# Two-layer trunk: feed-forward, pool-convolution and spatial-gating stages over 256 tokens

A Trainium2 kernel in raw Bass, and a series of changes to it. Each change is traced through the code, then its result is given.

The kernel runs six stages (four feed-forward, `mix0` and `mix1`) and a final norm, with weights streamed as 154 numbered slabs. The sync engine loads each slab into one of three parts of `raw`; the scalar engine copies it rounded into `w_hi`, the vector engine subtracts to give `w_lo`, and both are rings of six slots. The tensor engine forms each product with a slab from three matmuls on the high and low parts and raises `slab_used` once per slab. In a feed-forward step `gate` writes `sgh[:, 0]`, `product` writes `sgh[:, 1]`, and `product_hi` and `product_lo` split that into `act_hi` and `act_lo`. Explicit semaphores with running counts order the engines, and the `Fori` loops use counts that advance per pass.

## The inputs

The reference program's inputs, by name, type and shape:

~~~text
x: float32 [1, 256, 1024]
ffn1_norm: float32 [2, 1024]
ffn1_w_in: float32 [2, 1024, 5632]
ffn1_w_out: float32 [2, 2816, 1024]
mix_norm: float32 [2, 1024]
ffn2_norm: float32 [2, 1024]
ffn2_w_in: float32 [2, 1024, 5632]
ffn2_w_out: float32 [2, 2816, 1024]
ab_w_in: float32 [1, 1024, 1536]
pool_w: float32 [1, 4, 128, 128]
pool_b: float32 [1, 4, 128]
pool_scale: float32 [1, 512]
conv_w: float32 [1, 31, 512]
conv_b: float32 [1, 512]
conv_ln_g: float32 [1, 512]
conv_ln_b: float32 [1, 512]
ab_w_out: float32 [1, 1024, 1024]
sgu_w_in: float32 [1, 1024, 2048]
sgu_ln_g: float32 [1, 1024]
sgu_ln_b: float32 [1, 1024]
sgu_w: float32 [1, 8, 128, 128]
sgu_b: float32 [1, 8, 128]
sgu_w_out: float32 [1, 1024, 1024]
final_norm: float32 [1024]
~~~

## The kernel

This version passes the check below. Parts that the changes do not touch are left out, as marked.

~~~python
from contextlib import ExitStack
import concourse.bass as bass
from concourse import mybir
ALU = mybir.AluOpType
ACT = mybir.ActivationFunctionType
F32 = mybir.dt.float32
F32R = mybir.dt.float32r
I32 = mybir.dt.int32
P = 128
EPS = 1e-6
POOL_WINDOWS = (2, 4, 8, 16)
SLAB = 2048
WIDTH = 256
RAW = 3
RING = 6
def at(count, per, i):
    return count if i is None else i * per + count
def hybrid_trunk(nc, x, ffn1_norm, ffn1_w_in, ffn1_w_out, mix_norm, ffn2_norm, ffn2_w_in, ffn2_w_out,
                 ab_w_in, pool_w, pool_b, pool_scale, conv_w, conv_b, conv_ln_g, conv_ln_b, ab_w_out,
                 sgu_w_in, sgu_ln_g, sgu_ln_b, sgu_w, sgu_b, sgu_w_out, final_norm, out):
    _, T, D = x.shape
    TT = T // P
    KD = D // P
    FF = ffn1_w_out.shape[1]
    STEPS = FF // WIDTH
    POOL_CH = pool_scale.shape[1]
    CONV_CH = conv_b.shape[1]
    TAPS = conv_w.shape[1]
    CT = CONV_CH // P
    G = len(POOL_WINDOWS)
    HEADS = sgu_w.shape[1]
    HALF = D // 2
    assert TT == 2 and KD * WIDTH == SLAB and 2 * D == SLAB and STEPS == 11
    assert ffn1_norm.shape[0] == 2 and POOL_CH == G * P and CT == 4 and HEADS == 8 and G == 4
    FFN_SLABS, MIX0_SLABS, MIX1_SLABS = 3 * STEPS, 10, 12
    stages = [("ffn", ffn1_w_in[0], ffn1_w_out[0], ffn1_norm[0]), ("mix0", None, None, mix_norm[0]),
              ("ffn", ffn2_w_in[0], ffn2_w_out[0], ffn2_norm[0]),
              ("ffn", ffn1_w_in[1], ffn1_w_out[1], ffn1_norm[1]), ("mix1", None, None, mix_norm[1]),
              ("ffn", ffn2_w_in[1], ffn2_w_out[1], ffn2_norm[1])]
    gains = [s[3] for s in stages] + [final_norm]
    slabs_of = {"ffn": FFN_SLABS, "mix0": MIX0_SLABS, "mix1": MIX1_SLABS}
    banks_of = {"ffn": STEPS, "mix0": 3, "mix1": 4}
    base, fill0, ffn0 = [0], [0], [0]
    for kind, *_ in stages:
        base.append(base[-1] + slabs_of[kind])
        fill0.append(fill0[-1] + banks_of[kind])
        ffn0.append(ffn0[-1] + (STEPS if kind == "ffn" else 0))
    TOTAL = base[-1]
    order = []
    for k, (kind, *_) in enumerate(stages):
# ... lines 51 to 53 left out
        if kind == "mix1":
            order += [("spatial_w", 0), ("spatial_w", 1)] + [("spatial", j) for j in range(4)]
    small = {name: n for n, name in enumerate(order)}
    with ExitStack() as ctx:
        def sb(name, shape, dt=F32):
            return ctx.enter_context(nc.sbuf_tensor(name, shape, dt))
        def sem(name):
            return ctx.enter_context(nc.semaphore(name))
        raw = sb("raw", [P, RAW, SLAB])
        w_hi = sb("w_hi", [P, RING, SLAB], F32R)
        w_lo = sb("w_lo", [P, RING, SLAB], F32R)
# ... lines 65 to 86 left out
        ga = ctx.enter_context(nc.psum_tensor("ga", [P, 2, T], F32))
        ub = ctx.enter_context(nc.psum_tensor("ub", [P, 2, T], F32))
        acc = [[ctx.enter_context(nc.psum_tensor(f"acc{t}{h}", [P, HALF], F32)) for h in range(2)]
               for t in range(TT)]
        tp = [ctx.enter_context(nc.psum_tensor(f"tp{b}", [P, 512], F32)) for b in range(2)]
        PAD = 16
        LEAD = TAPS - 1
        PW = PAD + T
# ... lines 95 to 119 left out
        spatial_wT = scratch[:, 5120:5120 + HEADS * P].rearrange("p (h s) -> p h s", h=HEADS)
        spatial_w = sgh[:, :, :, :].rearrange("p a b t -> p (a b t)").rearrange("p (h s) -> p h s", h=HEADS)
        x_landed = sem("x_landed")
        gain_landed = [sem(f"gain_landed{i}") for i in range(2)]
        mix0_landed = sem("mix0_landed")
        mix1_landed = sem("mix1_landed")
        spatial_landed = sem("spatial_landed")
        raw_landed = [sem(f"raw_landed{i}") for i in range(RAW)]
        hi_split = sem("hi_split")
        lo_split = sem("lo_split")
        slab_used = sem("slab_used")
        first_out = sem("first_out")
        ga_free = sem("ga_free")
        ub_free = sem("ub_free")
        h_hi_done = sem("h_hi_done")
        h_done = sem("h_done")
        consts = sem("consts")
        corr_done = sem("corr_done")
        x_ready = sem("x_ready")
        ms_ready = sem("ms_ready")
        eps_ready = sem("eps_ready")
        rstd_ready = sem("rstd_ready")
        xs_ready = sem("xs_ready")
        small_full = sem("small_full")
        small_free = sem("small_free")
        xn_hi_ready = sem("xn_hi_ready")
        dve_step = sem("dve_step")
        cols_ready = sem("cols_ready")
        pooled_ready = sem("pooled_ready")
        mixed_ready = sem("mixed_ready")
        mix_hi = sem("mix_hi")
        mix_ready = sem("mix_ready")
        y_ready = sem("y_ready")
        yc_ready = sem("yc_ready")
        sq_ready = sem("sq_ready")
        diag_ready = sem("diag_ready")
        yn_ready = sem("yn_ready")
        post_ready = sem("post_ready")
        mask_ready = sem("mask_ready")
        v_ready = sem("v_ready")
        gu_ready = sem("gu_ready")
        gu_hi = sem("gu_hi")
        gu_done = sem("gu_done")
        out_landed = sem("out_landed")
        block = ctx.enter_context(nc.Block())
        @block.sync
        def _(sp):
            def load(n, src, i=None):
                if n >= RAW - 1:
                    sp.wait_ge(lo_split, at(n - RAW + 1, RING, i))
                sp.dma_start(raw[:, n % RAW, :].rearrange("p (c n) -> p c n", n=src.shape[-1]), src)\
                    .then_inc(raw_landed[n % RAW], 16)
            def gain_load(k):
                if k >= 2:
                    sp.wait_ge(xs_ready, 4 * (k - 1))
                sp.dma_start(gain[:, k % 2, :], gains[k].rearrange("(a d) -> a d", a=1).broadcast_to([P, D]))\
                    .then_inc(gain_landed[k % 2], 16)
            def in_view(w):
                return w.rearrange("(c p) n -> p c n", p=P)
            def out_view(w):
                return w.rearrange("(c p) n -> p c n", p=P)
            for t in range(TT):
                sp.dma_start(xres[:, t, :], x[0, t * P:(t + 1) * P, :]).then_inc(x_landed, 16)
                if t == 0:
                    gain_load(0)
            for k, (kind, w_in, w_out, _) in enumerate(stages):
                b = base[k]
                if kind == "ffn":
                    wi, wo = in_view(w_in), out_view(w_out)
                    load(b, wi[:, :, 0:WIDTH])
                    load(b + 1, wi[:, :, FF:FF + WIDTH])
                    if k == 0:
                        sp.dma_start(pw, pool_w[0].rearrange("g c d -> c g d")).then_inc(mix0_landed, 16)
                        sp.wait_ge(consts, 5)
                        sp.dma_start(tap_rows, conv_w[0]).then_inc(mix0_landed, 16)
                        rows = [pool_b[0], pool_scale[0].rearrange("(c p) -> c p", p=P),
                                conv_b[0].rearrange("(c p) -> c p", p=P),
                                conv_ln_g[0].rearrange("(c p) -> c p", p=P),
                                conv_ln_b[0].rearrange("(c p) -> c p", p=P)]
                        for r, src in enumerate(rows):
                            sp.dma_start(col_rows[r * CT:(r + 1) * CT, :], src).then_inc(mix0_landed, 16)
                    with sp.Fori(0, (STEPS - 3) // 2) as i:
                        for j in range(2):
                            n, s = b + 2 + 3 * j, 1 + j
                            load(n, wi[:, :, bass.ds(i * (2 * WIDTH) + s * WIDTH, WIDTH)], i)
                            load(n + 1, wi[:, :, bass.ds(i * (2 * WIDTH) + (FF + s * WIDTH), WIDTH)], i)
                            load(n + 2, wo[:, bass.ds(i * 4 + 2 * (s - 1), 2), :], i)
                    if k == 2:
                        sp.wait_ge(slab_used, base[2])
                        sp.dma_start(ln_g, sgu_ln_g[0].rearrange("(a d) -> a d", a=1).broadcast_to([P, D]))\
                            .then_inc(mix1_landed, 16)
                        sp.dma_start(ln_b, sgu_ln_b[0].rearrange("(a d) -> a d", a=1).broadcast_to([P, D]))\
                            .then_inc(mix1_landed, 16)
                        sp.dma_start(scratch[:, 4096:4096 + HEADS * P],
                                     sgu_b[0].rearrange("(a h) s -> a (h s)", a=1).broadcast_to([P, HEADS * P]))\
                            .then_inc(mix1_landed, 16)
                    n = b + 2 + 3 * (STEPS - 3)
                    for s in (STEPS - 2, STEPS - 1):
                        load(n, wi[:, :, s * WIDTH:(s + 1) * WIDTH])
                        load(n + 1, wi[:, :, FF + s * WIDTH:FF + (s + 1) * WIDTH])
                        n += 2
                    for s in range(STEPS - 3, STEPS):
                        load(n, wo[:, 2 * s:2 * s + 2, :])
                        n += 1
                elif kind == "mix0":
                    wi, wo = in_view(ab_w_in[0]), out_view(ab_w_out[0])
                    gate, a = POOL_CH + CONV_CH, POOL_CH
                    for j, c in enumerate((gate, a, 0, WIDTH, gate + WIDTH, a + WIDTH)):
                        load(b + j, wi[:, :, c:c + WIDTH])
                    for j in range(4):
                        load(b + 6 + j, wo[:, 2 * j:2 * j + 2, :])
                else:
                    wi, wo = in_view(sgu_w_in[0]), out_view(sgu_w_out[0])
                    for j in range(8):
                        c = (D + j * WIDTH) if j < 4 else (j - 4) * WIDTH
                        load(b + j, wi[:, :, c:c + WIDTH])
                    sp.wait_ge(slab_used, b)
                    sp.dma_start(spatial_w, sgu_w[0].rearrange("h s t -> s h t"))\
                        .then_inc(spatial_landed, 16)
                    for j in range(4):
                        load(b + 8 + j, wo[:, 2 * j:2 * j + 2, :])
                gain_load(k + 1)
            last = len(stages)
            for t in range(TT):
                for h in range(2):
                    sp.wait_ge(xs_ready, 4 * last + 2 * t + h + 1)
                    sp.dma_start(out[0, t * P:(t + 1) * P, h * HALF:(h + 1) * HALF],
                                 xs[:, t, h * HALF:(h + 1) * HALF]).then_inc(out_landed, 16)
            sp.wait_ge(out_landed, 16 * 2 * TT)
        @block.gpsimd
        def _(pool):
            pool.memset(minus_half[:, :], -0.5).then_inc(consts, 1)
            pool.memset(ident[:, :], 0.0).then_inc(consts, 1)
            pool.memset(ones[:, :], 1.0).then_inc(consts, 1)
            pool.memset(avg[:, :], 1.0 / CONV_CH).then_inc(consts, 1)
            pool.memset(scratch[:, 0:3 * G * PW + CT * (LEAD + T)], 0.0).then_inc(consts, 1)
            pool.wait_ge(consts, 5)
            pool.affine_select(out=ident[:, :], in_=ident[:, :], compare_op=ALU.not_equal, fill=1.0,
                               base=0, pattern=[[-1, P]], channel_multiplier=1).then_inc(consts, 1)
            pool.iota(cnt_i[:, :], pattern=[[1, 16]], base=1, channel_multiplier=0).then_inc(consts, 1)
            seen = 0
            def root(lo, hi):
                nonlocal seen
                seen += 1
                pool.wait_ge(eps_ready, seen)
                pool.tensor_tensor(rstd[:, lo:hi], ms_eps[:, lo:hi], minus_half[:, lo:hi], ALU.pow)\
                    .then_inc(rstd_ready, 1)
            for k in range(len(stages) + 1):
                for t in range(TT):
                    root(t, t + 1)
                kind = stages[k][0] if k < len(stages) else None
                if kind == "mix0":
                    root(0, TT)
                if kind == "mix1":
                    pool.wait_ge(spatial_landed, 16)
                    pool.affine_select(out=spatial_w, in_=spatial_w, compare_op=ALU.is_ge, fill=0.0, base=0,
                                       pattern=[[0, HEADS], [-1, P]], channel_multiplier=1)\
                        .then_inc(mask_ready, 1)
                    root(0, TT)
        @block.scalar
        def _(act):
            nxt = 0
            def split(n, i=None):
                act.wait_ge(raw_landed[n % RAW], at(16 * (n // RAW + 1), 16 * RING // RAW, i))
                if n >= RING:
                    act.wait_ge(slab_used, at(n - RING + 1, RING, i))
                act.activation(w_hi[:, n % RING, :], raw[:, n % RAW, :], ACT.Copy).then_inc(hi_split, 1)
            def split_to(n):
                nonlocal nxt
                while nxt <= min(n, TOTAL - 1):
                    split(nxt)
                    nxt += 1
            def norm(k):
                for t in range(TT):
# ... lines 294 to 301 left out
                    if k < len(stages):
                        for h in range(2):
                            n = small[("norm", k, t, h)]
                            act.wait_ge(small_full, n + 1)
                            act.activation(xn_hi[:, 4 * h:4 * h + 4, t * P:(t + 1) * P],
                                           tp[n % 2][:, :].rearrange("p (c t) -> p c t", c=4), ACT.Copy)\
                                .then_inc(xn_hi_ready, 1)
            def gate(n, f, func, i=None, per=2):
                act.wait_ge(slab_used, at(n + 1, RING, i))
                if f:
                    act.wait_ge(ub_free, at(f, per, i))
                act.activation(sgh[:, 0, :, :], ga[:, :, :], func).then_inc(ga_free, 1)
            def product_hi(slot, f, i=None):
                act.wait_ge(ub_free, at(f + 1, 2, i))
                act.activation(act_hi[:, 2 * slot:2 * slot + 2, :], sgh[:, 1, :, :], ACT.Copy)\
                    .then_inc(h_hi_done, 1)
            split_to(RING - 4)
            for k, (kind, *_) in enumerate(stages):
# ... lines 320 to 322 left out
                if kind == "ffn":
# ... lines 324 to 326 left out
                    split_to(b + 7)
                    with act.Fori(0, (STEPS - 3) // 2) as i:
                        for j in range(2):
                            n, s = b + 2 + 3 * j, 1 + j
# ... lines 331 to 334 left out
                            split(n + 8, i)
                    nxt += 3 * (STEPS - 3)
                    n = b + 2 + 3 * (STEPS - 3)
                    for s in (STEPS - 2, STEPS - 1):
                        gate(n, f + s, ACT.Silu)
                        split_to(n + 6)
                        product_hi(1 if s == STEPS - 2 else 2, f + s)
                        split_to(n + 7)
                        n += 2
                elif kind == "mix0":
                    gate(b, f, ACT.Sigmoid)
                    split_to(b + 7)
                    for j, (bank, free) in enumerate(((ga, ga_free), (ub, ub_free))):
                        act.wait_ge(slab_used, b + 3 + j)
                        act.wait_ge(consts, 5)
                        act.activation(u_pad[:, 2 * j:2 * j + 2, PAD:PAD + T], bank[:, :, :], ACT.Copy)\
# ... lines 351 to 369 left out
                else:
                    for j in range(4):
                        bank, free = ((ga, ga_free), (ub, ub_free))[j % 2]
                        act.wait_ge(slab_used, b + j + 1)
                        act.wait_ge(small_full, small[("norm", k, 1, 1)] + 1)
                        act.activation(xs[:, :, j * WIDTH:(j + 1) * WIDTH], bank[:, :, :], ACT.Gelu)\
                            .then_inc(free, 1)
                        split_to(b + (4, 7, 8, 9)[j])
                    act.wait_ge(mix1_landed, 16 * 3)
                    for j in range(4):
                        bank, free = ((ga, ga_free), (ub, ub_free))[j % 2]
                        act.wait_ge(slab_used, b + 5 + j)
                        act.activation(uT[:, 2 * j:2 * j + 2, :], bank[:, :, :], ACT.Gelu).then_inc(free, 1)
                        split_to(b + 10 + j)
# ... lines 384 to 389 left out
        def _(dve):
# ... lines 391 to 393 left out
            tsplit = []
            def split(n, i=None):
                dve.wait_ge(hi_split, at(n + 1, RING, i))
                dve.tensor_tensor(w_lo[:, n % RING, :], raw[:, n % RAW, :], w_hi[:, n % RING, :].bitcast(F32),
                                  ALU.subtract).then_inc(lo_split, 1)
            def split_to(n):
                nonlocal nxt
                while nxt <= min(n, TOTAL - 1):
                    split(nxt)
                    nxt += 1
            def own(instruction):
                nonlocal steps
                steps += 1
                instruction.then_inc(dve_step, 1)
                return steps
            def root_wait(value):
                nonlocal roots
                roots += 1
                value.then_inc(eps_ready, 1)
                dve.wait_ge(rstd_ready, roots)
            def norm(k):
                for t in range(TT):
                    if k:
                        scale = 0.5 if stages[k - 1][0] == "ffn" else 1.0
                        if t == 0:
                            dve.wait_ge(first_out, k)
                        else:
                            dve.wait_ge(slab_used, base[k])
                        for h in range(2):
                            xh = xres[:, t, h * HALF:(h + 1) * HALF]
                            dve.scalar_tensor_tensor(out=xh, in0=acc[t][h][:, :], scalar=scale, in1=xh,
                                                     op0=ALU.mult, op1=ALU.add).then_inc(x_ready, 1)
                    dve.wait_ge(ms_ready, 4 * k + 2 * t + 2)
                    root_wait(dve.tensor_scalar(ms_eps[:, t:t + 1], ms[:, t, 0:1], ms[:, t, 1:2], EPS,
                                                ALU.add, ALU.add))
                    dve.wait_ge(gain_landed[k % 2], 16 * (k // 2 + 1))
                    for h in range(2):
                        c = slice(h * HALF, (h + 1) * HALF)
                        dve.scalar_tensor_tensor(out=xs[:, t, c], in0=xres[:, t, c], scalar=rstd[:, t:t + 1],
                                                 in1=gain[:, k % 2, c], op0=ALU.mult, op1=ALU.mult)\
                            .then_inc(xs_ready, 1)
                    if k < len(stages):
                        for h in range(2):
                            n = small[("norm", k, t, h)]
                            dve.wait_ge(xn_hi_ready, 4 * k + 2 * t + h + 1)
                            hi = xn_hi[:, 4 * h:4 * h + 4, t * P:(t + 1) * P]
                            dve.tensor_tensor(xn_lo[:, 4 * h:4 * h + 4, t * P:(t + 1) * P],
                                              tp[n % 2][:, :].rearrange("p (c t) -> p c t", c=4),
                                              hi.bitcast(F32), ALU.subtract).then_inc(small_free, 1)
            def product(n, f, e=0, i=None, out=None):
                if e:
                    dve.wait_ge(h_done, at(e, 2, i))
                dve.wait_ge(slab_used, at(n + 1, RING, i))
                dve.wait_ge(ga_free, at(f + 1, 2, i))
                dve.tensor_tensor(sgh[:, 1, :, :] if out is None else out, ub[:, :, :], sgh[:, 0, :, :],
                                  ALU.mult).then_inc(ub_free, 1)
            def product_lo(slot, e, i=None):
                dve.wait_ge(h_hi_done, at(e + 1, 2, i))
                dve.tensor_tensor(act_lo[:, 2 * slot:2 * slot + 2, :], sgh[:, 1, :, :],
                                  act_hi[:, 2 * slot:2 * slot + 2, :].bitcast(F32), ALU.subtract)\
                    .then_inc(h_done, 1)
            dve.wait_ge(consts, 7)
            for g, w in enumerate(POOL_WINDOWS):
                dve.tensor_scalar(corr[:, g, :], cnt_i[:, :], float(w), 1.0 / w, ALU.min, ALU.mult)\
                    .then_inc(corr_done, 1)
            dve.wait_ge(corr_done, G)
            dve.reciprocal(corr[:, :, :], corr[:, :, :]).then_inc(corr_done, 1)
            split_to(RING - 4)
            for k, (kind, *_) in enumerate(stages):
                b, f, e = base[k], fill0[k], ffn0[k]
                norm(k)
                split_to(b + 3)
                if kind == "ffn":
                    split_to(b + 4)
                    product(b + 1, f, e)
                    product_lo(0, e)
                    split_to(b + 7)
                    with dve.Fori(0, (STEPS - 3) // 2) as i:
                        for j in range(2):
                            n, s = b + 2 + 3 * j, 1 + j
                            split(n + 6, i)
                            product(n + 1, f + s, e + s, i)
                            product_lo(s % 2, e + s, i)
                            split(n + 7, i)
                            split(n + 8, i)
                    nxt += 3 * (STEPS - 3)
                    n = b + 2 + 3 * (STEPS - 3)
                    for s in (STEPS - 2, STEPS - 1):
                        split_to(n + 6)
                        product(n + 1, f + s, e + s)
                        product_lo(1 if s == STEPS - 2 else 2, e + s)
                        split_to(n + 7)
                        n += 2
                elif kind == "mix0":
                    dve.wait_ge(consts, 5)
                    product(b + 1, f, out=conv_in[:, 0:2, LEAD:LEAD + T])
                    split_to(b + 7)
                    n = small["taps"]
                    dve.wait_ge(small_full, n + 1)
                    dve.tensor_copy(taps[:, :, :], tp[n % 2][:, 0:CT * TAPS].rearrange("p (c k) -> p c k", c=CT))\
                        .then_inc(small_free, 1)
                    n = small["columns"]
                    dve.wait_ge(small_full, n + 1)
                    dve.tensor_copy(cols[:, :, :], tp[n % 2][:, 0:5 * CT].rearrange("p (r c) -> p r c", c=CT))\
                        .then_inc(small_free, 1)
                    dve.wait_ge(small_free, n + 1)
                    def conv(c0):
                        nonlocal steps
                        first = steps
                        for c in (c0, c0 + 1):
                            own(dve.tensor_scalar(y[:, c, :], conv_in[:, c, 0:T], taps[:, c, 0:1],
                                                  cols[:, 2, c:c + 1], ALU.mult, ALU.add))
                        with dve.Fori(0, (TAPS - 1) // 5) as i:
                            for q in range(1, 6):
                                for a, c in enumerate((c0, c0 + 1)):
                                    dve.wait_ge(dve_step, at(first + 2 * (q - 1) + a + 1, 10, i))
                                    dve.scalar_tensor_tensor(
                                        out=y[:, c, :], in0=conv_in[:, c, bass.ds(i * 5 + q, T)],
                                        scalar=taps[:, c, bass.ds(i * 5 + q, 1)], in1=y[:, c, :],
                                        op0=ALU.mult, op1=ALU.add).then_inc(dve_step, 1)
                        steps = first + 2 * TAPS
# ... lines 515 to 530 left out
                    for g, w in enumerate(POOL_WINDOWS):
                        sums = (sum_a, sum_b)[g % 2]
                        dve.scalar_tensor_tensor(out=u_pad[:, g, PAD:], in0=sums[:, g, PAD:], scalar=1.0 / w,
                                                 in1=u_pad[:, g, PAD:], op0=ALU.mult, op1=ALU.subtract)\
                            .then_inc(pooled_ready, 1)
                    product(b + 5, f + 2, out=conv_in[:, 2:4, LEAD:LEAD + T])
                    for j in range(2):
                        n = small[("pool", j)]
# ... lines 539 to 562 left out
                    dve.wait_ge(small_full, n + 1)
                    own(dve.tensor_scalar(ms_eps[:, :], tp[n % 2][:, 0:TT], EPS, None, ALU.add))
                    dve.wait_ge(dve_step, steps)
                    dve.engine_nop().then_inc(small_free, 1)
                    root_wait(dve.engine_nop())
                    for t in range(TT):
                        dve.tensor_scalar(diag[:, t * P:(t + 1) * P], ident[:, :], rstd[:, t:t + 1], None,
                                          ALU.mult).then_inc(diag_ready, 1)
                    n = small["spread"]
# ... lines 572 to 584 left out
                else:
                    for j in range(4):
                        free = (ga_free, ub_free)[j % 2]
                        dve.wait_ge(free, f + j // 2 + 1)
                        for t in range(TT):
                            s = own(dve.bn_stats(stats[:, t, j, :], xs[:, t, j * WIDTH:(j + 1) * WIDTH]))
                        split_to(b + (4, 7, 8, 8)[j])
                    dve.wait_ge(dve_step, s)
                    for t in range(TT):
                        s = own(dve.bn_aggr(mv[:, t, :], stats[:, t, :, :].rearrange("p a b -> p (a b)")))
                    dve.wait_ge(dve_step, s)
                    root_wait(dve.tensor_scalar(ms_eps[:, :], mv[:, :, 1], EPS, None, ALU.add))
                    dve.wait_ge(mix1_landed, 16 * 3)
                    for t in range(TT):
# ... lines 599 to 604 left out
                    for j in range(2):
                        n = small[("spatial_w", j)]
                        dve.wait_ge(small_full, n + 1)
                        dve.tensor_copy(spatial_wT[:, 4 * j:4 * j + 4, :],
# ... lines 609 to 631 left out
        def _(pe):
            def three(dst, s_hi, s_lo, m_hi, m_lo, start, stop):
                pe.matmul(dst, s_hi, m_hi, start=start, stop=False)
                pe.matmul(dst, s_hi, m_lo, start=False, stop=False)
                return pe.matmul(dst, s_lo, m_hi, start=False, stop=stop)
            def slab_ready(n, i=None):
                pe.wait_ge(lo_split, at(n + 1, RING, i))
            def ring(w, n, c, a, m):
                return w[:, n % RING, c * (SLAB // m) + a:c * (SLAB // m) + a + P] if m == KD else None
            def slab_in(n, bank, tokens, halves=None):
                for j in range(2):
                    for c in range(KD):
                        if halves is not None and j == 0 and c % 4 == 0:
                            pe.wait_ge(small_free, halves + c // 4 + 1)
                        o = c * WIDTH + j * P
                        mm = three(bank[:, j, tokens], w_hi[:, n % RING, o:o + P], w_lo[:, n % RING, o:o + P],
                                   xn_hi[:, c, tokens], xn_lo[:, c, tokens], c == 0, c == KD - 1)
                return mm
            def slab_in_rows(n, bank, t, halves=None):
                tok = slice(t * P, (t + 1) * P)
                for c in range(KD):
                    if halves is not None and c % 4 == 0:
                        pe.wait_ge(small_free, halves + c // 4 + 1)
                    o = slice(c * WIDTH, (c + 1) * WIDTH)
                    mm = three(bank[:, t, :], xn_hi[:, c, tok], xn_lo[:, c, tok], w_hi[:, n % RING, o],
                               w_lo[:, n % RING, o], c == 0, c == KD - 1)
                return mm
            def slab_out(n, t, tile, start, stop):
                tok = slice(t * P, (t + 1) * P)
                for c in range(2):
                    for h in range(2):
                        o = slice(c * D + h * HALF, c * D + (h + 1) * HALF)
                        mm = three(acc[t][h][:, :], act_hi[:, tile + c, tok], act_lo[:, tile + c, tok],
                                   w_hi[:, n % RING, o], w_lo[:, n % RING, o], start and c == 0, stop and c == 1)
                return mm
            def small_bank(name):
                n = small[name]
                if n >= 2:
                    pe.wait_ge(small_free, n - 1)
                return tp[n % 2]
            def transposes(k, t):
                for h in range(2):
                    bank = small_bank(("norm", k, t, h))
                    pe.wait_ge(xs_ready, 4 * k + 2 * t + h + 1)
                    for c in range(4):
                        o = h * HALF + c * P
                        mm = pe.transpose(bank[:, c * P:(c + 1) * P], xs[:, t, o:o + P], ident[:, :])
                    mm.then_inc(small_full, 1)
            def first_pair(k, do, f):
                b = base[k]
                for t in range(TT):
                    transposes(k, t)
                    for a, (bank, free) in enumerate(((ga, ga_free), (ub, ub_free))):
                        if t == 0:
                            if f:
                                pe.wait_ge(free, f)
                            slab_ready(b + a)
                        mm = do(b + a, bank, t, small[("norm", k, t, 0)] if a == 0 else None)
                        if t == TT - 1:
                            mm.then_inc(slab_used, 1)
            def in_cols(n, bank, t, halves):
                return slab_in(n, bank, slice(t * P, (t + 1) * P), halves)
            def full_in(n, which, f, i=None, per=2):
                bank, free = ((ga, ga_free), (ub, ub_free))[which]
                slab_ready(n, i)
                pe.wait_ge(free, at(f, per, i))
                slab_in(n, bank, slice(0, T)).then_inc(slab_used, 1)
            def tail(slabs, ready):
                for t in range(TT):
                    for a, (n, tile) in enumerate(slabs):
                        if t == 0:
                            slab_ready(n)
                            ready(a)
                        mm = slab_out(n, t, tile, first_slab == n, a == len(slabs) - 1)
                        if t == TT - 1:
                            mm.then_inc(slab_used, 1)
                    if t == 0:
                        mm.then_inc(first_out, 1)
            pe.wait_ge(consts, 6)
            for k, (kind, *_) in enumerate(stages):
                b, f, e = base[k], fill0[k], ffn0[k]
                if kind == "ffn":
                    first_pair(k, in_cols, f)
                    def step_out(n, slot, done, start, i=None):
                        slab_ready(n, i)
                        pe.wait_ge(h_done, at(done, 2, i))
                        for t in range(TT):
                            mm = slab_out(n, t, 2 * slot, start, False)
                        mm.then_inc(slab_used, 1)
                    full_in(b + 2, 0, f + 1)
                    full_in(b + 3, 1, f + 1)
# ... lines 723 to 738 left out
                    tail([(n + a, 2 * a) for a in range(3)],
                         lambda a: pe.wait_ge(h_done, e + STEPS - 2 + a))
                elif kind == "mix0":
                    first_pair(k, in_cols, f)
# ... lines 743 to 760 left out
                    for j in range(2):
                        slab_ready(b + 6 + j)
                        pe.wait_ge(mix_ready, j + 1)
                        for t in range(TT):
                            mm = slab_out(b + 6 + j, t, 2 * j, j == 0, False)
                        mm.then_inc(slab_used, 1)
                    bank = small_bank("mean")
                    pe.wait_ge(y_ready, 1)
# ... lines 769 to 783 left out
                else:
                    first_pair(k, slab_in_rows, f)
                    for j in range(2, 4):
# ... lines 787 to 789 left out
                        for t in range(TT):
                            mm = slab_in_rows(b + j, bank, t)
                        mm.then_inc(slab_used, 1)
                    full_in(b + 4, 0, f + 2)
                    full_in(b + 5, 1, f + 2)
# ... lines 795 to 801 left out
                    def spatial(j):
                        bank = small_bank(("spatial", j))
                        pe.wait_ge(small_free, small[("spatial_w", 1)] + 1)
                        for a in range(2):
                            for t in range(TT):
                                h = 2 * j + a
                                pe.wait_ge(v_ready, t + 1)
                                o = (a * TT + t) * P
                                mm = pe.matmul(bank[:, o:o + P], xs[:, t, h * P:(h + 1) * P], spatial_wT[:, h, :],
                                               start=True, stop=True)
                        mm.then_inc(small_full, 1)
# ... lines 813 to 819 left out
_INS = ['x', 'ffn1_norm', 'ffn1_w_in', 'ffn1_w_out', 'mix_norm', 'ffn2_norm', 'ffn2_w_in', 'ffn2_w_out',
        'ab_w_in', 'pool_w', 'pool_b', 'pool_scale', 'conv_w', 'conv_b', 'conv_ln_g', 'conv_ln_b', 'ab_w_out',
        'sgu_w_in', 'sgu_ln_g', 'sgu_ln_b', 'sgu_w', 'sgu_b', 'sgu_w_out', 'final_norm']
_OUTS = [((1, 256, 1024), 'float32')]
def kernel(**inputs):
# ... lines 825 to 830 left out
    for name in _INS:
        a = _np.ascontiguousarray(inputs[name])
        arrays[f"in_{name}_dram"] = a
        args.append(nc.dram_tensor(f"in_{name}_dram", a.shape, _mybir.dt.from_np(a.dtype), kind="ExternalInput").ap())
    for i, (shape, dtype) in enumerate(_OUTS):
        dt = _mybir.dt.from_np(_np.dtype(dtype))
        args.append(nc.dram_tensor(f"out_{i}_dram", shape, dt, kind="ExternalOutput").ap())
# ... lines 838 to 842 left out
~~~

## The check

Each version is built for the chip and then run in the instruction-level simulator with its race detector on. The run must end, and the outputs must be finite and agree with the reference within bounds. A version can fail by a data race (a PSUM bank conflict among them), a semaphore race, a deadlock, NaN or inf, wrong values, a read of memory that it has not written, or a refusal by the build. The simulator fills memory that was never written with NaN and refuses most reads of bytes that still belong to an earlier tile.

## Change 1, to the kernel above

~~~diff
--- before.py
+++ after.py
@@ -233,9 +233,10 @@
                     for j in range(8):
                         c = (D + j * WIDTH) if j < 4 else (j - 4) * WIDTH
                         load(b + j, wi[:, :, c:c + WIDTH])
-                    sp.wait_ge(slab_used, b)
-                    sp.dma_start(spatial_w, sgu_w[0].rearrange("h s t -> s h t"))\
-                        .then_inc(spatial_landed, 16)
+                        if j == 1:
+                            sp.wait_ge(slab_used, b)
+                            sp.dma_start(spatial_w, sgu_w[0].rearrange("h s t -> s h t"))\
+                                .then_inc(spatial_landed, 16)
                     for j in range(4):
                         load(b + 8 + j, wo[:, 2 * j:2 * j + 2, :])
                 gain_load(k + 1)
~~~

The load of `spatial_w` and its wait on `slab_used` move from after the eight input slab loads of the `mix1` stage to just after the second of them. Two things are to be checked: whether every access to `sgh` by the earlier stages has ended once `slab_used` reaches `b`, and whether `slab_used` can reach `b` without any slab whose `load` now stands behind that wait.

In the `mix1` stage `b` is `base[4]`, 33 + 10 + 33 + 33 = 109. The last users of `sgh` before it belong to step 10 of the ffn stage with `k` = 3. There `gate` writes `sgh[:, 0]`, `product` reads it and writes `sgh[:, 1]`, `product_hi` waits on `ub_free`, and `product_lo` waits on `h_hi_done` and raises `h_done` to 33. `tail` waits for `h_done` at 31, 32 and 33 ahead of slabs 106, 107 and 108. The Trainium skill, "TensorE: Matmul & The Clock Gate", states that MATMULs complete in program order, so `slab_used` at 109 follows all these accesses.

Slabs 109 and 110 are loaded ahead of the wait and need only `lo_split` at 107 and 108. In step 10 `n` is 104: scalar and vector engine both run `split_to(n + 6)`, slab 110, before their last `product_hi` and `product_lo`. Slab 111 is asked for by `split_to(n + 7)`, behind those calls. Nothing that slabs 106 to 108 need stands behind the wait, so it is released.

Verdict: it passes the check.

Result: the version passed the check.

## Change 2, to the kernel above

~~~diff
--- before.py
+++ after.py
@@ -480,7 +480,7 @@
                     n = b + 2 + 3 * (STEPS - 3)
                     for s in (STEPS - 2, STEPS - 1):
                         split_to(n + 6)
-                        product(n + 1, f + s, e + s)
+                        product(n + 1, f + s)
                         product_lo(1 if s == STEPS - 2 else 2, e + s)
                         split_to(n + 7)
                         n += 2
~~~

The calls of `product` for the last two steps of each ffn stage no longer pass `e + s`, so they skip the wait on `h_done`. Two things are to be checked: whether `product_hi` on the scalar engine has read `sgh[:, 1]` before the next `product` overwrites it, and whether the preceding `product_lo` has read `sgh[:, 1]` before that same write.

In the first ffn stage `b`, `f` and `e` are 0. Step 8, the last of the `Fori`, has `product_hi` reading `sgh[:, 1]` and raising `h_hi_done` to 9. Its `product_lo` waits for `h_hi_done` at 9 on the vector queue, ahead of the `product` of step 9. The scalar engine's read is therefore over before the overwrite.

That `product_lo` also reads `sgh[:, 1]` and raises `h_done` to 9. The `product` of step 9 now waits for `slab_used` at 28 and `ga_free` at 10. Slabs 26 and 27 are input slabs, and step 8's output slab is slab 30, whose matmuls are the ones that wait for `h_done` at 9. `ga_free` at 10 comes from a `gate` behind the `product_hi` of step 8, which waited only for the `product` of step 8. The `split` of slab 32 reaches back, through its load, to `lo_split` at 30, which is earlier still.

No wait covers the `product_lo` of step 8, so the write to `sgh` races with its read. A chip would likely not be harmed: the Trainium skill, "PSUM — Partial Sum Buffer", calls VectorE's queue strict FIFO, and three splits lie between.

Verdict: it fails with a data race.

Result: the version failed with a data race.

~~~text
RaceCondition: Single-core race (core 0)
WRITE(sgh) without proper synchronization with prior op READ(sgh) which is DVE instruction #63, but this WRITE is only synchronized with DVE instructions through #62.
Prior Instruction I-1249 : DVE TensorTensor wait:S[h_hi_done]>=R[DVE_tmp_1244] out=[dt.float32r@act_lo_set:[[2048, 128], [1, 512]]] in=[dt.float32@sgh_set+512:[[1024, 128], [1, 512]], dt.float32@act_hi_set:[[2048, 128], [1, 512]]] op=AluOpType.subtract  update:S[h_done]++1
Current Instruction I-1264 : DVE TensorTensor wait:S[ga_free]>=10 out=[dt.float32@sgh_set+512:[[1024, 128], [1, 512]]] in=[dt.float32@ub_set:[[512, 128], [1, 512]], dt.float32@sgh_set:[[1024, 128], [1, 512]]] op=AluOpType.mult  update:S[ub_free]++1
~~~

## Change 3, to the kernel above

~~~diff
--- before.py
+++ after.py
@@ -165,7 +165,7 @@
         @block.sync
         def _(sp):
             def load(n, src, i=None):
-                if n >= RAW - 1:
+                if n >= RAW:
                     sp.wait_ge(lo_split, at(n - RAW + 1, RING, i))
                 sp.dma_start(raw[:, n % RAW, :].rearrange("p (c n) -> p c n", n=src.shape[-1]), src)\
                     .then_inc(raw_landed[n % RAW], 16)
~~~

The condition under which `load` waits on `lo_split` changes from `n >= RAW - 1` to `n >= RAW`. Two things are to be checked: whether the straight-line loads with `n` below `RAW` write parts of `raw` that hold no slab yet, and whether each pass of the first ffn stage's `Fori` writes `raw[:, 2, :]` only after the slab held there has been split.

The straight-line loads with `n` below 3 are `load(b, ...)` and `load(b + 1, ...)` at `b` = 0, slabs 0 and 1. Later stages start at slab 33 or above. These two fill `raw[:, 0, :]` and `raw[:, 1, :]` for the first time, so they need no wait.

In the first stage's `Fori`, `n` is 2 for the first load of a pass. `n` is a Python number, so the branch is settled when the kernel is built, and all four passes issue this load, of slabs 2, 8, 14 and 20, without a wait. Pass 0 ends with slabs 5, 6 and 7, which waited for `lo_split` at 3, 4 and 5. Pass 1 then sends slab 8 into `raw[:, 2, :]`, where slab 5 was sent. The sync engine has seen slabs 0 to 4 split; slab 5 needs `lo_split` at 6.

So the landing of slab 2 is known, and that of slab 5 is not. The Trainium skill, "DMA: Bandwidth & Descriptors", says a later DMA on a queue may finish its write before an earlier one. The two writes to `raw` race, and slab 5 can be lost before its split.

Verdict: it fails with a data race.

Result: the version failed with a data race.

~~~text
RaceCondition: Single-core race (core 0)
WRITE(raw) without proper synchronization with prior op WRITE(raw) that updates raw_landed2 to 32, but this WRITE only waited on raw_landed2 >= 16. Both are SDMA packets (numbered per (queue, engine) ring, over the whole run, in the order their producers registered them): prior is packets on HWDGE queue of SP (qSPDynamicHW) engines 0,1,2,3,4,5,6,7,8,9,10,11,12,13,14,15 (#15 on engine 0); current is packets on HWDGE queue of SP (qSPDynamicHW) engines 0,1,2,3,4,5,6,7,8,9,10,11,12,13,14,15 (#18 on engine 0): same ring (engine 0), but no packet from #15 up to (not including) #18 carries DMB or WB, [cut]
[cut]
~~~

## Change 4, to the kernel above

~~~diff
--- before.py
+++ after.py
@@ -213,6 +213,12 @@
                         sp.dma_start(scratch[:, 4096:4096 + HEADS * P],
                                      sgu_b[0].rearrange("(a h) s -> a (h s)", a=1).broadcast_to([P, HEADS * P]))\
                             .then_inc(mix1_landed, 16)
+                    with sp.Fori(0, (STEPS - 3) // 2) as i:
+                        for j in range(2):
+                            n, s = b + 2 + 3 * j, 1 + j
+                            load(n, wi[:, :, bass.ds(i * (2 * WIDTH) + s * WIDTH, WIDTH)], i)
+                            load(n + 1, wi[:, :, bass.ds(i * (2 * WIDTH) + (FF + s * WIDTH), WIDTH)], i)
+                            load(n + 2, wo[:, bass.ds(i * 4 + 2 * (s - 1), 2), :], i)
                     n = b + 2 + 3 * (STEPS - 3)
                     for s in (STEPS - 2, STEPS - 1):
                         load(n, wi[:, :, s * WIDTH:(s + 1) * WIDTH])
~~~

A second copy of the `Fori` that loads the middle slabs of each ffn stage is added after the `k == 2` block, and the first copy stays. Two things are to be checked: whether the increments of `raw_landed` still match the counts for which the scalar `split` waits, and whether the `lo_split` waits keep every load off a part of `raw` whose slab is still to be split.

In the first ffn stage the first copy of the `Fori` sends slabs 2 to 25. `raw_landed[2]` counts slabs 2, 5 and so on to 23, eight loads, 128. The scalar `split` of slab 26 waits for 16 * (26 // 3 + 1) = 144. With the second copy the ninth increment comes from a repeated load of slab 2, so the counts no longer match and slab 2's data would be split as slab 26. That wait is met only once the repeated load has landed, so the issue of that load comes first.

The last load of the first copy, slab 25, waits for `lo_split` at 18 + 7 - 2 = 23, which shows slabs 0 to 22 split. The second copy opens with `load(n, ...)` at `n` = 2 and pass 0, whose wait is `at(0, RING, i)`, a count of 0. It writes `raw[:, 2, :]`, where slab 23 was sent.

Slab 23 is split only when `lo_split` reaches 24. The newest slab of that part known to have landed is slab 20. The repeated load and the load of slab 23 write the same bytes of `raw` with no wait between them that shows slab 23 landed: a data race.

Verdict: it fails with a data race.

Result: the version failed with a data race.

~~~text
RaceCondition: Single-core race (core 0)
WRITE(raw) without proper synchronization with prior op WRITE(raw) that updates raw_landed2 to 128, but this WRITE only waited on raw_landed2 >= 112. Both are SDMA packets (numbered per (queue, engine) ring, over the whole run, in the order their producers registered them): prior is packets on HWDGE queue of SP (qSPDynamicHW) engines 0,1,2,3,4,5,6,7,8,9,10,11,12,13,14,15 (#33 on engine 0); current is packets on HWDGE queue of SP (qSPDynamicHW) engines 0,1,2,3,4,5,6,7,8,9,10,11,12,13,14,15 (#36 on engine 0): same ring (engine 0), but no packet from #33 up to (not including) #36 carries DMB or W [cut]
[cut]
~~~

## Change 5, on top of change 1

~~~diff
--- before.py
+++ after.py
@@ -198,12 +198,6 @@
                                 conv_ln_b[0].rearrange("(c p) -> c p", p=P)]
                         for r, src in enumerate(rows):
                             sp.dma_start(col_rows[r * CT:(r + 1) * CT, :], src).then_inc(mix0_landed, 16)
-                    with sp.Fori(0, (STEPS - 3) // 2) as i:
-                        for j in range(2):
-                            n, s = b + 2 + 3 * j, 1 + j
-                            load(n, wi[:, :, bass.ds(i * (2 * WIDTH) + s * WIDTH, WIDTH)], i)
-                            load(n + 1, wi[:, :, bass.ds(i * (2 * WIDTH) + (FF + s * WIDTH), WIDTH)], i)
-                            load(n + 2, wo[:, bass.ds(i * 4 + 2 * (s - 1), 2), :], i)
                     if k == 2:
                         sp.wait_ge(slab_used, base[2])
                         sp.dma_start(ln_g, sgu_ln_g[0].rearrange("(a d) -> a d", a=1).broadcast_to([P, D]))\
@@ -213,6 +207,12 @@
                         sp.dma_start(scratch[:, 4096:4096 + HEADS * P],
                                      sgu_b[0].rearrange("(a h) s -> a (h s)", a=1).broadcast_to([P, HEADS * P]))\
                             .then_inc(mix1_landed, 16)
+                    with sp.Fori(0, (STEPS - 3) // 2) as i:
+                        for j in range(2):
+                            n, s = b + 2 + 3 * j, 1 + j
+                            load(n, wi[:, :, bass.ds(i * (2 * WIDTH) + s * WIDTH, WIDTH)], i)
+                            load(n + 1, wi[:, :, bass.ds(i * (2 * WIDTH) + (FF + s * WIDTH), WIDTH)], i)
+                            load(n + 2, wo[:, bass.ds(i * 4 + 2 * (s - 1), 2), :], i)
                     n = b + 2 + 3 * (STEPS - 3)
                     for s in (STEPS - 2, STEPS - 1):
                         load(n, wi[:, :, s * WIDTH:(s + 1) * WIDTH])
@@ -441,9 +441,7 @@
                             dve.tensor_tensor(xn_lo[:, 4 * h:4 * h + 4, t * P:(t + 1) * P],
                                               tp[n % 2][:, :].rearrange("p (c t) -> p c t", c=4),
                                               hi.bitcast(F32), ALU.subtract).then_inc(small_free, 1)
-            def product(n, f, e=0, i=None, out=None):
-                if e:
-                    dve.wait_ge(h_done, at(e, 2, i))
+            def product(n, f, i=None, out=None):
                 dve.wait_ge(slab_used, at(n + 1, RING, i))
                 dve.wait_ge(ga_free, at(f + 1, 2, i))
                 dve.tensor_tensor(sgh[:, 1, :, :] if out is None else out, ub[:, :, :], sgh[:, 0, :, :],
@@ -466,14 +464,14 @@
                 split_to(b + 3)
                 if kind == "ffn":
                     split_to(b + 4)
-                    product(b + 1, f, e)
+                    product(b + 1, f)
                     product_lo(0, e)
                     split_to(b + 7)
                     with dve.Fori(0, (STEPS - 3) // 2) as i:
                         for j in range(2):
                             n, s = b + 2 + 3 * j, 1 + j
                             split(n + 6, i)
-                            product(n + 1, f + s, e + s, i)
+                            product(n + 1, f + s, i)
                             product_lo(s % 2, e + s, i)
                             split(n + 7, i)
                             split(n + 8, i)
@@ -481,7 +479,7 @@
                     n = b + 2 + 3 * (STEPS - 3)
                     for s in (STEPS - 2, STEPS - 1):
                         split_to(n + 6)
-                        product(n + 1, f + s, e + s)
+                        product(n + 1, f + s)
                         product_lo(1 if s == STEPS - 2 else 2, e + s)
                         split_to(n + 7)
                         n += 2
~~~

The ffn `Fori` of slab loads moves behind the `k == 2` block, and `product` loses its `e` argument and its wait on `h_done`. Two things are to be checked: whether `slab_used` can reach `base[2]` without any slab the moved loop loads, and whether `product_hi` and `product_lo` have both read `sgh[:, 1]` before the next `product` writes it.

At `k` = 2 the wait asks for `base[2]` = 33 + 10 = 43, which counts slabs 0 to 42. With any other `k` the block is skipped and the order of loads is unchanged. What decides comes earlier, at `k` = 0.

In pass 0 there, step 1 runs `product`, `product_hi` and `product_lo` on `sgh[:, 1]`. `product_lo` waits for `h_hi_done` at 2, so the scalar read is over before the vector queue moves on to step 2. Its own read ends with `h_done` at 2, and no wait on that remains in `product`.

The `product` of step 2 waits for `slab_used` at 7, and step 1's output slab is slab 7, the eighth. It waits for `ga_free` at 3, from a `gate` behind a `product_hi` that waited only for the `product` of step 1. The `split` of slab 11 reaches back to `lo_split` at 9, which precedes step 1's `product`. The write to `sgh` races with `product_lo`. On a chip the in-order vector queue, with three splits between, would likely keep them apart.

Verdict: it fails with a data race.

Result: the version failed with a data race.

~~~text
RaceCondition: Single-core race (core 0)
WRITE(sgh) without proper synchronization with prior op READ(sgh) which is DVE instruction #28, but this WRITE is only synchronized with DVE instructions through #27.
Prior Instruction I-1224 : DVE TensorTensor wait:S[h_hi_done]>=R[DVE_tmp_1219] out=[dt.float32r@act_lo_set+512:[[2048, 128], [1, 512]]] in=[dt.float32@sgh_set+512:[[1024, 128], [1, 512]], dt.float32@act_hi_set+512:[[2048, 128], [1, 512]]] op=AluOpType.subtract  update:S[h_done]++1
Current Instruction I-1243 : DVE TensorTensor wait:S[ga_free]>=R[DVE_tmp_1240] out=[dt.float32@sgh_set+512:[[1024, 128], [1, 512]]] in=[dt.float32@ub_set:[[512, 128], [1, 512]], dt.float32@sgh_set:[[1024, 128], [1, 512]]] op=AluOpType.mult  update:S[ub_free]++1
~~~

## Change 6, on top of change 1

~~~diff
--- before.py
+++ after.py
@@ -213,6 +213,12 @@
                         sp.dma_start(scratch[:, 4096:4096 + HEADS * P],
                                      sgu_b[0].rearrange("(a h) s -> a (h s)", a=1).broadcast_to([P, HEADS * P]))\
                             .then_inc(mix1_landed, 16)
+                    with sp.Fori(0, (STEPS - 3) // 2) as i:
+                        for j in range(2):
+                            n, s = b + 2 + 3 * j, 1 + j
+                            load(n, wi[:, :, bass.ds(i * (2 * WIDTH) + s * WIDTH, WIDTH)], i)
+                            load(n + 1, wi[:, :, bass.ds(i * (2 * WIDTH) + (FF + s * WIDTH), WIDTH)], i)
+                            load(n + 2, wo[:, bass.ds(i * 4 + 2 * (s - 1), 2), :], i)
                     n = b + 2 + 3 * (STEPS - 3)
                     for s in (STEPS - 2, STEPS - 1):
                         load(n, wi[:, :, s * WIDTH:(s + 1) * WIDTH])
@@ -441,9 +447,7 @@
                             dve.tensor_tensor(xn_lo[:, 4 * h:4 * h + 4, t * P:(t + 1) * P],
                                               tp[n % 2][:, :].rearrange("p (c t) -> p c t", c=4),
                                               hi.bitcast(F32), ALU.subtract).then_inc(small_free, 1)
-            def product(n, f, e=0, i=None, out=None):
-                if e:
-                    dve.wait_ge(h_done, at(e, 2, i))
+            def product(n, f, i=None, out=None):
                 dve.wait_ge(slab_used, at(n + 1, RING, i))
                 dve.wait_ge(ga_free, at(f + 1, 2, i))
                 dve.tensor_tensor(sgh[:, 1, :, :] if out is None else out, ub[:, :, :], sgh[:, 0, :, :],
@@ -466,14 +470,14 @@
                 split_to(b + 3)
                 if kind == "ffn":
                     split_to(b + 4)
-                    product(b + 1, f, e)
+                    product(b + 1, f)
                     product_lo(0, e)
                     split_to(b + 7)
                     with dve.Fori(0, (STEPS - 3) // 2) as i:
                         for j in range(2):
                             n, s = b + 2 + 3 * j, 1 + j
                             split(n + 6, i)
-                            product(n + 1, f + s, e + s, i)
+                            product(n + 1, f + s, i)
                             product_lo(s % 2, e + s, i)
                             split(n + 7, i)
                             split(n + 8, i)
@@ -481,7 +485,7 @@
                     n = b + 2 + 3 * (STEPS - 3)
                     for s in (STEPS - 2, STEPS - 1):
                         split_to(n + 6)
-                        product(n + 1, f + s, e + s)
+                        product(n + 1, f + s)
                         product_lo(1 if s == STEPS - 2 else 2, e + s)
                         split_to(n + 7)
                         n += 2
~~~

A second copy of the ffn `Fori` of slab loads is added after the `k == 2` block, and `product` loses its `e` argument and its wait on `h_done`. Two things are to be checked: whether `product_hi` and `product_lo` have both read `sgh[:, 1]` before the next `product` writes it, and whether each slab number reaches `raw` and counts in `raw_landed` exactly once.

In the first ffn stage, pass 0, step 1's `product` writes `sgh[:, 1]`, and `product_hi` and `product_lo` read it. `product_lo` waits for `h_hi_done` at 2, which ends the scalar read before the vector queue reaches step 2. Its own read is marked by `h_done` at 2, for which `product` no longer waits. The `product` of step 2 has `slab_used` at 7, slabs 0 to 6, while step 1's output slab is number 7. It has `ga_free` at 3, from a `gate` whose preceding `product_hi` waited for step 1's `product` only. The `split` of slab 11 leads back to `lo_split` at 9, before that `product`. So the write to `sgh` races with the read in `product_lo`; on a chip the in-order vector queue, with three splits between, would likely keep this pair apart.

The second copy of the `Fori` sends slabs 2 to 25 again, so each reaches `raw` and counts in `raw_landed` twice. That is a second fault. It comes later: the first copy ends with slab 25, which waits for `lo_split` at 23, and the split of slab 22 stands behind step 2 in the vector queue.

Verdict: it fails with a data race.

Result: the version failed with a data race.

~~~text
RaceCondition: Single-core race (core 0)
WRITE(sgh) without proper synchronization with prior op READ(sgh) which is DVE instruction #28, but this WRITE is only synchronized with DVE instructions through #27.
Prior Instruction I-1482 : DVE TensorTensor wait:S[h_hi_done]>=R[DVE_tmp_1477] out=[dt.float32r@act_lo_set+512:[[2048, 128], [1, 512]]] in=[dt.float32@sgh_set+512:[[1024, 128], [1, 512]], dt.float32@act_hi_set+512:[[2048, 128], [1, 512]]] op=AluOpType.subtract  update:S[h_done]++1
Current Instruction I-1501 : DVE TensorTensor wait:S[ga_free]>=R[DVE_tmp_1498] out=[dt.float32@sgh_set+512:[[1024, 128], [1, 512]]] in=[dt.float32@ub_set:[[512, 128], [1, 512]], dt.float32@sgh_set:[[1024, 128], [1, 512]]] op=AluOpType.mult  update:S[ub_free]++1
~~~
